# A change to a kernel

A Trainium2 kernel in Tile. Each change is traced through the code before it is run; then its result is given, and at the end why.

## The inputs

From the reference program:

~~~python
D_MODEL = 1024
BATCH = 1
SEQ = 1024
DEPTH = 2
CHUNK = 64
N_AB = (DEPTH + 1) // 2
N_C = DEPTH // 2
RMS_EPS = 1e-6
RG_WIDTH = D_MODEL
RG_BLOCKS = 16
RG_BLOCK = RG_WIDTH // RG_BLOCKS
RG_CONV = 4
RG_C = 8.0
HG_HEADS = 8
HG_DK = D_MODEL // HG_HEADS
HG_DV = D_MODEL // HG_HEADS
HG_KW = HG_HEADS * HG_DK
HG_VW = HG_HEADS * HG_DV
AB_SPLITS = (RG_WIDTH, RG_WIDTH, HG_KW, HG_KW, HG_VW, HG_VW)
AB_IN = sum(AB_SPLITS)
AB_OUT = RG_WIDTH + HG_VW
RW_HEAD = 64
RW_HEADS = D_MODEL // RW_HEAD
RW_WIDTH = RW_HEADS * RW_HEAD
RW_DECAY_LORA = 64
RW_AAA_LORA = 64
RW_GN_EPS = 64e-5
kernel_name = "hybrid_rglru_hgrn2_rwkv7_trunk"
_first_inputs = setup_inputs
_narrow_inputs = setup_inputs
~~~

The reference program's inputs, by name, type and shape:

~~~text
x: float32 [1, 1024, 1024]
pre_norm: float32 [2, 1024]
post_norm: float32 [2, 1024]
ab_w_in: float32 [1, 1024, 6144]
ab_w_out: float32 [1, 2048, 1024]
rg_conv_w: float32 [1, 4, 1024]
rg_conv_b: float32 [1, 1024]
rg_w_a: float32 [1, 16, 64, 64]
rg_b_a: float32 [1, 1024]
rg_w_x: float32 [1, 16, 64, 64]
rg_b_x: float32 [1, 1024]
rg_lambda: float32 [1, 1024]
hg_lower_bounds: float32 [3, 1024]
hg_out_norm: float32 [1, 128]
rw_mu: float32 [1, 6, 1024]
rw_w_in: float32 [1, 4, 1024, 1024]
rw_w_out: float32 [1, 1024, 1024]
rw_w0: float32 [1, 1024]
rw_w1: float32 [1, 1024, 64]
rw_w2: float32 [1, 64, 1024]
rw_a0: float32 [1, 1024]
rw_a1: float32 [1, 1024, 64]
rw_a2: float32 [1, 64, 1024]
rw_k_k: float32 [1, 1024]
rw_k_a: float32 [1, 1024]
rw_r_k: float32 [1, 16, 64]
rw_ln_w: float32 [1, 1024]
rw_ln_b: float32 [1, 1024]
~~~

## The kernel

This version passes the check below. Parts that the changes do not touch are left out, as marked.

~~~python
from contextlib import ExitStack
import concourse.bass as bass
import concourse.tile as tile
from concourse import mybir
from concourse.masks import make_identity
F32 = mybir.dt.float32
F32R = mybir.dt.float32r
U8 = mybir.dt.uint8
AF = mybir.ActivationFunctionType
ALU = mybir.AluOpType
AX = mybir.AxisListType
PSUM = bass.MemoryType.PSUM
DRAM = bass.MemoryType.DRAM
P = 128
S = 1024
D = 1024
KT = D // P
HALF = 512
EPS = 1e-6
GN_EPS = 64e-5
KAPPA = 0.6065306597126334
VECS = ["pre0", "pre1", "cw0", "cw1", "cw2", "cw3", "cb", "ba", "bx", "lam", "lb0", "lb1", "lb2",
        "mu0", "mu1", "mu2", "mu3", "mu4", "mu5", "w0", "a0", "kk", "ka", "rk"]
VIDX = {n: i * KT for i, n in enumerate(VECS)}
NV = len(VECS) * KT
class Steps:
    def __init__(self, gen, parts):
        self.gen, self.parts = gen, parts
    def __iter__(self):
        return self
    def __next__(self):
        return next(self.gen)
class Net:
    def __init__(self, tc, ctx, a, out):
        self.tc, self.nc, self.ctx, self.a, self.out = tc, tc.nc, ctx, a, out
        self.const = ctx.enter_context(tc.tile_pool(name="const", bufs=1))
        self.dram = ctx.enter_context(tc.tile_pool(name="dram", bufs=1, space=DRAM))
# ... lines 38 to 44 stand in the diff
        self.pss = self.psx.enter_context(self.pool("pss", 4, space=PSUM))
        self.dps = lambda: self.psd.tile([P, HALF], F32, name="mm")
        self.consts()
        self.mgd = [self.dram.tile([P, S], F32, name=f"mgd{k}") for k in range(2 * KT)]
        self.x1d = self.dram.tile([S, D], F32, name="x1d")
    def run(self, until=9):
        self.layer0()
        if until == 0:
            self.psx.close()
            return
        self.u1ctx = ExitStack()
        self.u1pool = self.u1ctx.enter_context(self.pool("u1", KT, side="right"))
        self.earlyx = ExitStack()
# ... lines 58 to 64 stand in the diff
            self.u1ctx.close()
            self.psx.close()
            return
        self.layer1_proj()
    def pool(self, name, bufs, **kw):
        return self.tc.tile_pool(name=name, bufs=bufs, reuse_waits="tile", **kw)
# ... lines 71 to 80 left out
    def v(self, name, e):
        i = VIDX[name] + e
        return self.vec[:, i:i + 1]
# ... lines 84 to 101 left out
        self.order, self.queue = list(units), []
    def load_unit(self, first=False):
        nc, i = self.nc, self.order.pop(0)
        parts = []
        for h in range(2):
            w = self.wp.tile([P, 1024], F32, name="w", bufs=2)
            nc.sync.dma_start(out=w, in_=self.a["W"][i, :, h * 1024:(h + 1) * 1024])
            hi = self.wp.tile([P, 1024], F32R, name="wh")
            nc.scalar.copy(hi, w)
            lo = self.wp.tile([P, 1024], F32R, name="wl")
# ... lines 112 to 114 left out
    def unit(self):
        if not self.queue:
            self.queue.append(self.load_unit())
        w = self.queue.pop(0)
        if self.order and not self.queue:
            self.queue.append(self.load_unit())
        return w
    def split(self, x, hi, lo, eng=None):
        self.nc.scalar.copy(hi, x)
        (eng or self.nc.vector).tensor_sub(lo, x, hi.bitcast(F32))
    def dense_t2(self, w, e, uh, ul, th):
        nc = self.nc
        ps = self.psd.tile([P, HALF], F32, name="mm")
        for k in range(KT):
            wh, wl = w[k // 4]
            c = k % 4 * 256 + e * P
            a, b = uh[th][k], ul[th][k]
            nc.tensor.matmul(ps, lhsT=wh[:, c:c + P], rhs=a, start=(k == 0), stop=False)
            nc.tensor.matmul(ps, lhsT=wh[:, c:c + P], rhs=b, start=False, stop=False)
            nc.tensor.matmul(ps, lhsT=wl[:, c:c + P], rhs=a, start=False, stop=(k == KT - 1))
            if k % 4 == 3:
                yield
        return ps
    def dense_t(self, *args):
        g = self.dense_t2(*args)
        try:
            while True:
                next(g)
        except StopIteration as e:
            return e.value
    def dense_n(self, w, uh, ul, tt):
        nc = self.nc
        ps = self.dps()[:, 0:256]
        sl = slice(tt % 4 * P, (tt % 4 + 1) * P)
# ... lines 149 to 156 left out
    def rstd(self, pool, ss, n, scale, eps):
        nc = self.nc
        r = pool.tile([P, n], F32, name="rstd")
        nc.gpsimd.tensor_scalar(r, ss, scale, eps, ALU.mult, ALU.add)
        nc.gpsimd.tensor_tensor(r, r, self.mhalf[:, 0:n], ALU.pow)
        return r
    def rstd2(self, pool, ss, n, scale, eps):
        nc = self.nc
        v, r, t = (pool.tile([P, n], F32, name=f"{k}{n}") for k in ("rv", "rr", "rt"))
        nc.vector.tensor_scalar(v, ss, scale, eps, ALU.mult, ALU.add)
        nc.scalar.activation(r, v, AF.Sqrt)
        nc.vector.reciprocal(r, r)
        nc.vector.tensor_mul(t, r, r)
        nc.vector.scalar_tensor_tensor(t, t, -0.5, v, ALU.mult, ALU.mult)
        nc.vector.scalar_tensor_tensor(r, t, 1.5, r, ALU.add, ALU.mult)
        return r
    def norm_rows(self, pool, x, sq):
        nc = self.nc
        ss = pool.tile([P, 1], F32, name="ss")
        nc.scalar.activation(sq, x, AF.Square, accum_out=ss)
        return self.rstd(pool, ss, 1, 1.0 / D, EPS)
    def layer0(self):
        tc, nc, a = self.tc, self.nc, self.a
        with ExitStack() as cx:
            uh, ul = ([[self.mx.tile([P, HALF], F32R, name=f"x{n}{th}") for _ in range(KT)] for th in range(2)] for n in "hl")
            rgk = cx.enter_context(self.pool("rgk", 1))
            with ExitStack() as c2:
# ... lines 184 to 187 left out
                with ExitStack() as c3:
# ... lines 189 to 199 left out
                    for tt, x in enumerate(xs):
# ... lines 201 to 203 left out
                        th, sl = tt // 4, slice(tt % 4 * P, (tt % 4 + 1) * P)
# ... lines 205 to 241 left out
        ps = self.pss.tile([P, HALF], F32, name="sm")
        self.tc.cur_priority += 100000
        for _ in range(n):
# ... lines 245 to 277 left out
    def hgrn_dense(self, c, big, uh, ul, trees):
        nc = self.nc
        self.gates, self.slot = set(), 0
        for j in range(4):
            V, G = ([big.tile([P, 4, 256], F32, name=name, bufs=n) for _ in range(2)] for name, n in (("V", 3), ("G", 2)))
# ... lines 283 to 317 left out
                    K = hp.tile([P, HALF], F32, name="K", bufs=4)
# ... lines 319 to 335 left out
    def advance(self, gens):
        self.slot += 1
        for g in gens[:2 if self.slot % 2 == 0 else 1]:
            if next(g, True) is not None:
                gens.remove(g)
    def hgrn_half(self, hp, stp, th, j, tr, st, diag, lev):
# ... lines 342 to 359 left out
        bc = lambda x, *shape: x.broadcast_to([P, *shape])
# ... lines 361 to 369 left out
        for i, (Q, F, K, V, G, row) in enumerate(tr):
# ... lines 371 to 442 left out
        KN, po, prev, OG = [], [], [], []
        for Q, F, K, V, G, row in tr:
# ... lines 445 to 452 left out
        for i, (Q, F, K, V, G, row) in enumerate(tr):
# ... lines 454 to 470 left out
        for i, (Q, F, K, V, G, row) in enumerate(tr):
            po.append(self.pss.tile([P, 4, P], F32, name="sm"))
# ... lines 473 to 489 left out
        for i, (Q, F, K, V, G, row) in enumerate(tr):
# ... lines 491 to 512 left out
    def rglru(self, cx, uh, ul):
# ... lines 514 to 544 left out
        for j in range(4):
# ... lines 546 to 582 left out
            TT = rp.tile([P, 4, HALF], F32, name="T", bufs=1)
            for i, (e, th, xc, gr) in enumerate(inst):
                T = TT[:, i]
# ... lines 586 to 599 left out
    def out0(self, cx):
        tc, nc, a = self.tc, self.nc, self.a
        up = self.u1pool
        order = [2, 3, 0, 1]
        mp = self.mx
        rp = cx.enter_context(self.pool("rows", 1))
        self.mt, self.rt, self.mixt = rp, ("xr", 3), "mix"
# ... lines 607 to 609 left out
        for th in range(2):
# ... lines 611 to 626 left out
            Y = [rp.tile([P, D], F32, name="Y", bufs=4) for _ in range(4)]
            ss = rp.tile([P, 4, 2], F32, name="ss4", bufs=2)
            for dh in range(2):
                ps = [self.pss.tile([P, HALF], F32, name="sm") if dh else self.psd.tile([P, HALF], F32, name="mm") for _ in range(4)]
                for gi, kg in enumerate(order):
# ... lines 632 to 635 left out
                    for i, (k4, t4) in enumerate(steps):
                        k = kg * 4 + k4
                        (wh, wl), c = w[k4 // 2], k4 % 2 * 512
                        first, last = gi == 0 and k4 == 0, gi == 3 and k4 == 3
                        h, l = wh[:, c:c + 512], wl[:, c:c + 512]
                        sl = slice(t4 * P, (t4 + 1) * P)
# ... lines 642 to 644 left out
                        if last:
                            ds = slice(dh * HALF, (dh + 1) * HALF)
                            sq = rp.tile([P, HALF], F32, name="sq1")
                            nc.scalar.activation(sq, ps[t4], AF.Square, accum_out=ss[:, t4, dh:dh + 1])
                            nc.vector.tensor_mul(Y[t4][:, ds], ps[t4], post[:, ds])
                            if dh == 1:
                                if t4 == 0:
                                    finish = self.finish(rp, th, Y, ss)
                                next(finish)
                        if i % 4 == 3:
                            if (th, dh) == (1, 1) and gi > 1:
                                next(early)
                            elif (dh, gi) != (1, 3):
                                next(finish, None)
            if th == 0:
                early = self.mix_parts(mp, 0, 0)
                r0 = early.parts
        lora = self.lora(0)
        r1 = self.mix_parts(mp, 0, 1)
        self.rmix = ((r0[0], r1.parts[0]), (r0[1], r1.parts[1]))
# ... lines 665 to 671 stand in the diff
        for _ in finish:
            next(lora, None)
        for _ in lora:
            pass
        for _ in range(KT):
            next(r1)
    def finish(self, rp, th, Y, ss):
        nc, a = self.nc, self.a
        for t4 in range(4):
            tt = th * 4 + t4
            y = Y[t4]
            s1 = rp.tile([P, 1], F32, name="s1", bufs=2)
            nc.gpsimd.tensor_add(s1, ss[:, t4, 0:1], ss[:, t4, 1:2])
            r = self.rstd(rp, s1, 1, 1.0 / D, EPS)
            s2 = rp.tile([P, 2], F32, name="s2", bufs=2)
            for dh in range(2):
                ds = slice(dh * HALF, (dh + 1) * HALF)
                x = rp.tile([P, HALF], F32, name="xr", bufs=3)
                nc.sync.dma_start(out=x, in_=a["x"][tt * P:(tt + 1) * P, ds])
                nc.vector.scalar_tensor_tensor(y[:, ds], y[:, ds], r, x, ALU.mult, ALU.add)
                sq = rp.tile([P, HALF], F32, name="sq1")
                nc.scalar.activation(sq, y[:, ds], AF.Square, accum_out=s2[:, dh:dh + 1])
            nc.sync.dma_start(out=self.x1d[tt * P:(tt + 1) * P, :], in_=y)
            s1 = rp.tile([P, 1], F32, name="s1", bufs=2)
            nc.gpsimd.tensor_add(s1, s2[:, 0:1], s2[:, 1:2])
            r = self.rstd(rp, s1, 1, 1.0 / D, EPS)
            nc.vector.tensor_scalar(y, y, r, None, ALU.mult)
            yield
        for k in range(KT):
            ps = self.pss.tile([P, HALF], F32, name="sm")
            for t4 in range(4):
                nc.tensor.transpose(ps[:, t4 * P:(t4 + 1) * P], Y[t4][:, k * P:(k + 1) * P], self.ident)
# ... lines 704 to 714 stand in the diff
        o = 1 + th * HALF
        u, sh = self.ut[k][:, o:o + HALF], self.ut[k][:, o - 1:o - 1 + HALF]
        nc.scalar.mul(out, u, self.omu[:, p * KT + k:p * KT + k + 1])
        nc.vector.scalar_tensor_tensor(out, sh, self.v(f"mu{p}", k), out, ALU.mult, ALU.add)
    def mix_parts(self, mp, p, th, eng=None):
        parts = [], []
        def steps():
            for k in range(KT):
                for x, n in zip(parts, "hl"):
                    x.append(mp.tile([P, HALF], F32R, name=f"x{n}{th}"))
                m = self.mt.tile([P, HALF], F32, name="mix", tag=self.mixt, bufs=2)
                self.mix(p, k, th, m)
                self.split(m, parts[0][k], parts[1][k], eng[k % len(eng)] if isinstance(eng, tuple) else eng)
                yield
        return Steps(steps(), parts)
    def mixes(self, mp, p, th, eng=None):
        hi = [mp.tile([P, HALF], F32R, name=f"xh{th}") for _ in range(KT)]
        lo = [mp.tile([P, HALF], F32R, name=f"xl{th}") for _ in range(KT)]
        for k in range(KT):
            m = self.mt.tile([P, HALF], F32, name="mix", tag=self.mixt, bufs=2)
            self.mix(p, k, th, m)
            self.split(m, hi[k], lo[k], eng)
        return hi, lo
# ... lines 738 to 740 left out
        self.l1 = [[c.tile([P, KT, P], F32R, name=f"l1{n}{i}", bufs=1) for n in "hl"] for i in range(2)]
# ... lines 742 to 753 left out
    def lora(self, th):
        nc = self.nc
        sl, o = slice(th * HALF, (th + 1) * HALF), 1 + th * HALF
        ps = self.pss.tile([P, HALF], F32, name="sm")
        for k in range(KT):
            uh, ul = (self.mt.tile([P, 1 + HALF], F32R, name=f"u{n}", bufs=2) for n in "hl")
# ... lines 760 to 771 left out
    def lora_parts(self, th, x):
        sl = slice(th * HALF, (th + 1) * HALF)
        for i in range(2):
            r, r2 = slice(64 * i, 64 * i + 64), slice(64 - 64 * i, 128 - 64 * i)
            hi = self.LT[i][r, sl]
            self.nc.scalar.copy(hi, x[r])
            self.nc.vector.tensor_sub(self.LT[i][r2, sl], x[r], hi.bitcast(F32))
    def layer1_consts(self):
# ... lines 780 to 784 left out
        nc.vector.tensor_scalar(self.omu, self.vec[:, mu0:mu0 + 6 * KT], -1.0, 1.0, ALU.mult, ALU.add)
        cols = lambda n: self.vec[:, VIDX[n]:VIDX[n] + KT]
        self.hw0, self.ha0, self.hka, self.omka = (c.tile([P, KT], F32, name=n) for n in ("hw0", "ha0", "hka", "omka"))
        nc.vector.tensor_scalar(self.hw0, cols("w0"), 0.5, None, ALU.mult)
        nc.vector.tensor_scalar(self.ha0, cols("a0"), 0.5, None, ALU.mult)
        nc.vector.tensor_scalar(self.hka, cols("ka"), 0.5, None, ALU.mult)
        nc.vector.tensor_scalar(self.omka, cols("ka"), -0.5, 1.0, ALU.mult, ALU.add)
    def layer1_proj(self):
        tc, nc, a = self.tc, self.nc, self.a
        dt = lambda n, s: self.dram.tile(s, F32, name=n)
# ... lines 795 to 797 left out
        self.wd = [dt(f"wd{i}", [16, 64, 64]) for i in range(16)]
        self.ddd = dt("ddd", [8, 16, 8, 16])
        self.ytd = [dt(f"ytd{i}", [P, HALF]) for i in range(16)]
# ... lines 801 to 815 stand in the diff
                    for i in range(2):
                        r, r2 = slice(64 * i, 64 * i + 64), slice(64 - 64 * i, 128 - 64 * i)
                        nc.gpsimd.tensor_copy(self.l2h[i][r], l2[r])
# ... lines 819 to 886 stand in the diff
            for th in range(2):
                for j in (a, a + 1):
                    if th == 0:
                        w[j] = self.unit()
                    for tt in range(4 * th, 4 * th + 4):
                        piece(w[j], hi, lo, j, tt)
                        yield
    def vpiece(self, w, hi, lo, j, tt):
        nc = self.nc
        ps = self.dense_n(w, hi, lo, tt)
# ... lines 897 to 903 stand in the diff
        nc.sync.dma_start(out=self.vd[rs, :, cs], in_=vo)
    def gpiece(self, w, hi, lo, j, tt):
        nc = self.nc
        ps = self.dense_n(w, hi, lo, tt)
        rs, cs = slice(tt * P, (tt + 1) * P), slice(j * 256, (j + 1) * 256)
        o = self.mt.tile([P, 2, 256], F32, name="vg", tag=self.vgt, bufs=self.vgb)[:, 0]
# ... lines 910 to 918 stand in the diff
        def dps():
            self.nd += 1
            return self.bank("pd" if self.nd % 2 else "pe")
# ... lines 922 to 1003 stand in the diff
                break
            if next(self.solves[0], True) is not None:
                self.solves.pop(0)
        for g in self.merges[:2]:
# ... lines 1008 to 1014 stand in the diff
    def solve_pairs(self, i):
        for _ in zip(self.invert(i), self.invert(i + 1)):
            yield
        self.merges += [self.merge(ch) for ch in range(4 * i, 4 * i + 8)]
    def output_weight(self, dh, i):
        nc = self.nc
        w = self.wp.tile([P, 1024], F32, name="w", bufs=2)
        nc.gpsimd.dma_start(out=w, in_=self.a["W"][48 + i // 2 * 2 + dh, :, i % 2 * 1024:(i % 2 + 1) * 1024])
        for q in range(2):
            hi = self.mp.tile([P, HALF], F32R, name=f"xh{dh}")
# ... lines 1025 to 1031 stand in the diff
        cs = slice(th * 8, (th + 1) * 8)
# ... lines 1033 to 1038 stand in the diff
        pa = self.pss.tile([P, HALF], F32, name="l")
        nc.tensor.matmul(pa, lhsT=self.l2h[1][:, es], rhs=LT[1][:, sl], start=True, stop=False)
        nc.tensor.matmul(pa, lhsT=self.l2l[64:128, es], rhs=LT[1][64:128, sl], start=False, stop=True)
        SG, IC = t("SG"), t("IC")
        nc.scalar.activation(SG, pw, AF.Tanh, scale=0.5, bias=self.hw0[:, e:e + 1])
        nc.scalar.activation(IC, pa, AF.Tanh, scale=0.5, bias=self.ha0[:, e:e + 1])
        KP = t("KP")
        nc.scalar.activation(KP, IC, AF.Identity, scale=self.hka[:, e:e + 1], bias=self.omka[:, e:e + 1])
# ... lines 1047 to 1076 stand in the diff
        ps = self.pss.tile([P, 8, 64], F32, name="s")
        for c in range(8):
            for h in range(2):
                hs = slice(64 * h, 64 * h + 64)
# ... lines 1081 to 1087 stand in the diff
            for h in range(2):
                hs = slice(64 * h, 64 * h + 64)
# ... lines 1090 to 1107 stand in the diff
            nc.tensor.transpose(ps[:, q, :], T[32:64, q * P:(q + 1) * P], self.ident[32:64, 32:64])
        for th in range(2):
            nc.scalar.copy(self.bon[:, 4 * th:4 * th + 4], ps[:, :, 16 * th:16 * th + 16].rearrange("p q (h e) -> p q h e", e=KT))
        D = T[0:32]
        nc.vector.reciprocal(D, D)
        nc.vector.tensor_scalar(D, D, 1e24, 0.5, ALU.min, ALU.mult)
        for th in range(2):
            for ci in range(8):
                nc.sync.dma_start(out=self.ddd[ci, :, 4 * th:4 * th + 4, :],
                                  in_=D[16 * th:16 * th + 16].rearrange("p (a c t) -> p a c t", c=8, t=16)[:, :, ci, :])
    def invert_consts(self):
# ... lines 1119 to 1122 left out
        self.D = iv.tile([P, 8, 16], F32, name="D", bufs=1)
# ... lines 1124 to 1130 left out
    def invert(self, g):
# ... lines 1132 to 1141 left out
        for q in range(2):
            D = self.D[:, 2 * g + q:2 * g + q + 1, :].broadcast_to([P, 16, 16])
# ... lines 1144 to 1165 left out
    def merge(self, ch):
        nc = self.nc
        W = self.im.tile([P, KT, 64], F32, name="W16", bufs=2)
# ... lines 1169 to 1180 left out
        X = self.im.tile([P, KT, 64], F32, name="X16", bufs=1)
        nc.vector.transpose(X.rearrange("p e t -> p (e t)"), W.rearrange("p e t -> p (e t)"))
        yield
        ps = self.bank("pi").rearrange("p (e t) -> p e t", t=64)
# ... lines 1185 to 1190 left out
        ps = self.bank("pi").rearrange("p (e t) -> p e t", t=64)
# ... lines 1192 to 1202 left out
        ps = self.bank("pi").rearrange("p (e t) -> p e t", t=64)
# ... lines 1204 to 1211 left out
        ps = self.bank("pi").rearrange("p (e t) -> p e t", t=64)
# ... lines 1213 to 1245 left out
    def bank(self, name):
        tag, n = self.BANKS[name]
        return self.psb.tile([P, HALF], F32, name=name, tag=tag, bufs=n)
    def values(self, ch):
        nc = self.nc
        SV = self.SV[ch] = self.cc[ch % 2].tile([P, 2, KT, 64], F32, name="SV")
        for h in range(2):
            o = 64 - 64 * h
            nc.sync.dma_start(out=SV[o:o + 64, h].rearrange("p e v -> p (e v)"),
                              in_=self.vd[ch * 64:(ch + 1) * 64, 0, h * HALF:(h + 1) * HALF])
        while ch not in self.done:
            self.background(8)
        YT = self.YTc[ch] = self.cc[ch % 2].tile([P, KT, 64], F32, name="YTc")
        nc.sync.dma_start(out=YT.rearrange("p e t -> p (e t)"), in_=self.ytd[ch])
    def gram(self, ch):
        nc = self.nc
        GM = self.cc[ch % 2].tile([P, 2, KT, P], F32, name="GM")
        for h in range(2):
            hs = slice(64 * h, 64 * h + 64)
            nc.sync.dma_start(out=GM[hs, h], in_=self.ard[ch, hs])
        BK = self.big.tile([P, KT, P], F32, name="BK")
        nc.sync.dma_start(out=BK, in_=self.bkd[ch])
        RB = self.cc[ch % 2].tile([P, KT, 64], F32, name="RB")
        bc = lambda x, n: x.rearrange("p (o t) -> p o t", o=1).broadcast_to([n, 4, x.shape[-1]])
        yield
        for eg in range(2):
            ps = [self.bank("pg").rearrange("p (q t) -> p q t", t=P) for _ in range(2)]
            for q in range(4):
                for h in range(2):
                    hs = slice(64 * h, 64 * h + 64)
                    nc.tensor.matmul(ps[h][:, q, :], lhsT=BK[hs, eg * 4 + q, :], rhs=GM[hs, h, eg * 4 + q, :],
                                     start=True, stop=True)
            for h in range(2):
                es = slice(eg * 4, eg * 4 + 4)
                b, k = slice(64 * h, 64 * h + 64), slice(64 - 64 * h, 128 - 64 * h)
                nc.vector.tensor_mul(GM[k, h, es, :], ps[h][k], bc(self.gm[k, :], 64))
                nc.vector.tensor_mul(RB[b, es, :], ps[h][b, :, 64:128], bc(self.gm[b, 64:128], 64))
            yield
        BS = self.big.tile([P, KT, P], F32, name="BS", tag="BS")
        eg_ = self.egc[:, ch, :].rearrange("p (e o) -> p e o", o=1).broadcast_to([P, KT, P])
        nc.gpsimd.tensor_mul(BS, BK, eg_)
        NK = self.cc[ch % 2].tile([P, KT, P], F32, name="NK")
        for eg in range(2):
            ps = self.bank("pt").rearrange("p (q t) -> p q t", t=P)
            for q in range(4):
                nc.tensor.transpose(ps[:, q, :], BS[:, eg * 4 + q, :], self.ident)
            nc.scalar.copy(NK[:, eg * 4:eg * 4 + 4, :], ps)
        self.G[ch] = GM, RB, NK
    def chain(self, ch):
        nc = self.nc
        GM, RB, NK = self.G.pop(ch)
        SV, YT = self.SV.pop(ch), self.YTc.pop(ch)
# ... lines 1298 to 1300 left out
        ps = pv(self.bank("pc"))
# ... lines 1302 to 1305 left out
        py = pv(self.bank("py"))
        for e, h in eh:
            nc.tensor.matmul(py[H[h], e, :], lhsT=GM[:, h, e, 64:128], rhs=SV[:, h, e, :], start=(e == 0), stop=False,
                             skip_group_check=True)
# ... lines 1310 to 1315 left out
        ps = pv(self.bank("pc"))
        for e, h in eh:
            nc.tensor.matmul(ps[H[h], e, :], lhsT=YT[H[h], e, :], rhs=B[H[h], e, :], start=True, stop=True)
        for h in range(2):
            (nc.scalar.copy if h else nc.vector.tensor_copy)(SV[H[h], h], ps[H[h]])
        yield
        if ch < 15:
            ps = pv(self.bank("pc"))
            for e, h in eh:
                nc.tensor.matmul(ps[H[h], e, :], lhsT=NK[:, e, H[h]], rhs=SV[:, h, e, :], start=True, stop=True)
            for h in range(2):
                nc.vector.tensor_add(self.SV[ch + 1][H[h], h], ps[H[h]], se[H[h]])
        yield
        for e, h in eh:
            nc.tensor.matmul(py[H[h], e, :], lhsT=RB[H[h], e, :], rhs=SV[H[h], h, e, :], start=False, stop=(e == KT - 1),
# ... lines 1331 to 1348 stand in the diff
            hs = slice(64 * h, 64 * h + 64)
            src = (slice(ch * 64, (ch + 1) * 64), slice(h * HALF, (h + 1) * HALF))
            nc.sync.dma_start(out=V[hs], in_=self.vd[src[0], 1, src[1]])
            nc.sync.dma_start(out=G[hs], in_=self.gd[src])
# ... lines 1353 to 1384 stand in the diff
        nc.sync.dma_start(out=x1, in_=self.x1d[sl, :])
        for dh in range(2):
            ds = slice(dh * HALF, (dh + 1) * HALF)
            po = self.bank("po")
            for k in range(KT):
                h, l = self.W[k, dh]
# ... lines 1391 to 1415 stand in the diff
    f = {k: np.asarray(v) for k, v in inputs.items()}
    w_in = f["ab_w_in"][0].reshape(KT, P, 24, 256).transpose(2, 1, 0, 3).reshape(24, P, 2048)
    w_out0 = f["ab_w_out"][0].reshape(4, 4, P, 2, 512).transpose(0, 3, 2, 1, 4).reshape(8, P, 2048)
    rw = f["rw_w_in"][0]
    vg = rw[2:].reshape(2, D, KT, 2, 64).transpose(0, 1, 3, 2, 4).reshape(2, D, D)
    rw = np.concatenate([rw[:2], vg], axis=0)
    rw = rw.reshape(4, KT, P, 4, 256).transpose(0, 3, 2, 1, 4).reshape(16, P, 2048)
    w_out1 = f["rw_w_out"][0].reshape(4, 2, 2, 64, D).transpose(0, 2, 1, 3, 4).reshape(D, D)
    w_out1 = w_out1.reshape(2, 4, P, 2, 512).transpose(0, 3, 2, 1, 4).reshape(4, P, 2048)
    W = np.concatenate([w_in, w_out0, rw, w_out1], axis=0)
    src = {"pre0": f["pre_norm"][0], "pre1": f["pre_norm"][1], "cb": f["rg_conv_b"][0], "ba": f["rg_b_a"][0],
           "bx": f["rg_b_x"][0], "lam": f["rg_lambda"][0], "w0": f["rw_w0"][0], "a0": f["rw_a0"][0],
           "kk": f["rw_k_k"][0], "ka": f["rw_k_a"][0], "rk": f["rw_r_k"][0].reshape(-1)}
# ... lines 1429 to 1457 left out
~~~

## The check

Each version is built for the chip and then run in the instruction-level simulator with its race detector on. The run must end, and the outputs must be finite and agree with the reference within bounds. A version can fail by a data race, a semaphore race, a deadlock, NaN or inf, wrong values, a read of memory that it has not written, or a refusal by the build. The simulator fills memory that was never written with NaN and refuses most reads of bytes that still belong to an earlier tile. Tile gives a tile its slot at its first write; tiles of one tag take their slots in the order in which the code first writes them, while other ready work may be reordered; a deadlock over slots is found when the kernel is built.

## Change 1, to the kernel above

~~~diff
--- before.py
+++ after.py
@@ -38,7 +38,7 @@
         self.weights([b + j for j in range(3) for b in (16, 8, 12, 20)] + [11, 15, 19, 23]
                      + [b + j for j in range(4) for b in (0, 4)]
                      + [24 + kg * 2 + dh for th in range(2) for dh in range(2) for kg in (2, 3, 0, 1)]
-                     + list(range(32, 48)))
+                     + list(range(32, 40)) + list(range(44, 48)) + list(range(40, 44)))
         self.mx = ctx.enter_context(self.pool("mx", KT))
         self.psx = ExitStack()
         self.psd = self.psx.enter_context(self.pool("psd", 4, space=PSUM))
@@ -58,7 +58,7 @@
         self.early = self.earlyx.enter_context(self.pool("early", 1, side="right"))
         self.layer1_consts()
         self.lora_consts()
-        self.rd = self.dram.tile([KT, P, S], F32, name="rd")
+        self.rkd = [self.dram.tile([KT, P, S], F32, name=f"{n}d") for n in "rk"]
         with ExitStack() as cx:
             self.out0(cx)
         if until == 1:
@@ -665,7 +665,7 @@
         self.rw = [self.unit(), self.unit()]
         for j in range(2):
             for e2 in range(2):
-                for _ in self.receptance(self.rw[j], j, 0, e2):
+                for _ in self.channels(self.rw[j], 0, self.rmix, j, 0, e2):
                     for _ in range(1 if j == 0 else 2):
                         next(finish, None)
                     next(lora, None)
@@ -704,11 +704,11 @@
             o = 1 + th * HALF
             nc.scalar.mul(self.ut[k][:, o:o + HALF], ps, self.v("pre1", k))
             yield
-    def receptance(self, w, j, th, e2):
-        ps = yield from self.dense_t2(w, e2, *self.rmix, th)
+    def channels(self, w, i, parts, j, th, e2):
+        ps = yield from self.dense_t2(w, e2, *parts, th)
         o = self.mt.tile([P, HALF], F32, name="r", tag=self.rt[0], bufs=self.rt[1])
         self.nc.scalar.copy(o, ps)
-        self.nc.sync.dma_start(out=self.rd[2 * j + e2, :, th * HALF:(th + 1) * HALF], in_=o)
+        self.nc.sync.dma_start(out=self.rkd[i][2 * j + e2, :, th * HALF:(th + 1) * HALF], in_=o)
         yield
     def mix(self, p, k, th, out):
         nc = self.nc
@@ -801,15 +801,17 @@
         self.vd = dt("vd", [S, 2, D])
         self.gd = dt("gd", [S, D])
         both = lambda x, y: ((x[0], y[0]), (x[1], y[1]))
+        slots = [(j, th) for a in (0, 2) for th in range(2) for j in (a, a + 1)]
         with ExitStack() as cx:
             mp = self.mx
+            self.mt, self.rt, self.vgb, self.vgt = cx.enter_context(self.pool("mt", 2)), ("st", 3), 3, "st"
             with ExitStack() as c2:
                 lp = c2.enter_context(self.pool("lora", 1))
                 self.l2h = [lp.tile([P, D], F32R, name=f"l2h{i}") for i in range(2)]
                 self.l2l = lp.tile([P, D], F32R, name="l2l")
                 self.LT = [lp.tile([P, S], F32R, name=f"LT{i}") for i in range(2)]
                 with ExitStack() as c3:
-                    self.mt, self.rt = c3.enter_context(self.pool("mt", 2)), ("r", 2)
+                    mt, self.mt = self.mt, c3.enter_context(self.pool("lt", 2))
                     self.zero_blocks(self.mt)
                     l2 = self.mt.tile([P, D], F32, name="l2", bufs=1)
                     nc.sync.dma_start(out=l2, in_=a["lora2"])
@@ -819,68 +821,74 @@
                         nc.gpsimd.tensor_copy(self.l2h[i][r2], l2[r])
                         nc.gpsimd.tensor_sub(self.l2l[r], l2[r], self.l2h[i][r].bitcast(F32))
                     self.lora_parts(0, self.LT0)
+                    lt, self.mt = self.mt, mt
                     for j in range(2):
                         for e2 in range(2):
-                            for _ in self.receptance(self.rw[j], j, 1, e2):
+                            for _ in self.channels(self.rw[j], 0, self.rmix, j, 1, e2):
                                 pass
+                    self.mt = lt
                     for _ in self.lora(1):
                         pass
-                    k0 = self.mix_parts(mp, 1, 0)
-                    for j in (2, 3):
-                        w = self.unit()
-                        for th in range(2):
-                            for e2 in range(2):
-                                for _ in self.receptance(w, j, th, e2):
-                                    if (j, th) == (3, 1):
-                                        next(k0, None), next(k0, None)
-                    for _ in k0:
-                        pass
-                    hi, lo = both(k0.parts, self.mixes(mp, 1, 1))
+                    self.mt = mt
                 self.psx.close()
                 self.earlyx.close()
                 with ExitStack() as c3:
-                    kp = c3.enter_context(self.pool("kp", 2))
-                    sel = kp.tile([P, 120], F32, name="SQ", bufs=1)
-                    nc.gpsimd.memset(sel, 0.0)
-                    for h in range(2):
-                        nc.gpsimd.memset(sel[64 * h:64 * h + 64, 56 + 8 * h:57 + 8 * h], 1.0)
-                    self.sel = kp.tile([P, 120], F32R, name="sel", bufs=1)
-                    nc.gpsimd.tensor_copy(self.sel, sel)
-                    cst = kp.tile([P, 8, 64], F32, name="cst", bufs=1)
-                    nc.gpsimd.memset(cst, 1.0)
-                    nc.gpsimd.memset(cst[:, :, 0:1], 0.0)
-                    self.cst = cst
                     self.psd = c3.enter_context(self.pool("psd2", 3, space=PSUM))
                     self.pss = c3.enter_context(self.pool("pss2", 2, space=PSUM))
-                    self.nb = self.pss.tile([64, HALF], F32, name="n", bufs=1)
+                    k0, k1, g0, g1, v0, v1 = (self.mix_parts(mp, p, th, e) for p, e in
+                                              ((1, (nc.gpsimd, None)), (3, nc.gpsimd), (2, nc.gpsimd)) for th in range(2))
+                    for j, th in slots[4:]:
+                        if th == 0:
+                            self.rw.append(self.unit())
+                        for e2 in range(2):
+                            for _ in self.channels(self.rw[j], 0, self.rmix, j, th, e2):
+                                if th == 1:
+                                    next(k0, None)
+                    for _ in k0:
+                        pass
+                    kp = c3.enter_context(self.pool("kp", 2))
+                    self.prep_consts(kp)
+                    order = [(2 * j + e2, th) for j, th in slots for e2 in range(2)]
                     run = []
-                    advance = lambda: [g for g in run if next(g, True) is None]
-                    order = [(j, th) for j in range(2) for th in range(2)] + [(2, 0), (3, 0), (2, 1), (3, 1)]
-                    w, self.mt, self.vgb, self.vgt = {}, kp, 2, "AB"
-                    self.mixt = "KK"
-                    v0, v1 = (self.mix_parts(mp, 2, th, (nc.gpsimd, nc.gpsimd, None)) for th in range(2))
-                    for j, th in order:
+                    def advance(new):
+                        if new and order:
+                            run.append(self.prep(kp, *order.pop(0)))
+                        run[:] = [g for g in run if next(g, True) is None]
+                    kmix, w, n = both(k0.parts, k1.parts), {}, 0
+                    for j, th in slots:
                         if j not in w:
                             w[j] = self.unit()
                         for e2 in range(2):
-                            e = 2 * j + e2
-                            pk = []
-                            run.append(self.prep(kp, e, th, pk))
-                            next(run[-1])
-                            pk.append(self.dense_t(w[j], e2, hi, lo, th))
-                            run = advance()
-                            if j > 1 and th == 1:
-                                next(v0), next(v0)
-                    vh, vl = both(v0.parts, v1.parts)
-                    vg = self.pieces(self.vpiece, vh, vl)
-                    for i in range(6):
-                        run = advance()
-                        self.vgt = ("AB", "R", "KP")[i // 2]
-                        next(vg)
-                        next(v1, None)
-                        if i < 4:
-                            next(v1, None)
-            self.chain_phase(cx, mp, vg, 32 - 6)
+                            for i, _ in enumerate(self.channels(w[j], 1, kmix, j, th, e2)):
+                                if n < 4:
+                                    next(k1, None)
+                            if n > 3:
+                                advance(n % 2 == 0)
+                            if n > 11:
+                                next(g0), next(g0)
+                            n += 1
+                    gg = self.pieces(self.gpiece, *both(g0.parts, g1.parts))
+                    for n in range(32):
+                        if n < 8:
+                            next(g1)
+                        next(gg)
+                        advance(n % 3 == 0)
+                        if n > 23:
+                            next(v0)
+                    while run:
+                        advance(False)
+            self.chain_phase(cx, mp, self.pieces(self.vpiece, *both(v0.parts, v1.parts)), v1)
+    def prep_consts(self, kp):
+        nc = self.nc
+        self.sel = kp.tile([P, 120], F32, name="sel", bufs=1)
+        nc.gpsimd.memset(self.sel, 0.0)
+        for h in range(2):
+            nc.gpsimd.memset(self.sel[64 * h:64 * h + 64, 56 + 8 * h:57 + 8 * h], 1.0)
+        cst = kp.tile([P, 8, 64], mybir.dt.bfloat16, name="cst", bufs=1)
+        nc.gpsimd.memset(cst, 1.0)
+        nc.gpsimd.memset(cst[:, :, 0:1], 0.0)
+        self.cst = cst
+        self.nb = self.pss.tile([64, HALF], F32, name="n", bufs=1)
     def pieces(self, piece, hi, lo):
         for a in (0, 2):
             w = {}
@@ -897,7 +905,11 @@
         rs, cs = slice(tt * P, (tt + 1) * P), slice(j * 256, (j + 1) * 256)
         vo = self.mt.tile([P, 2, 256], F32, name="vg", tag=self.vgt, bufs=self.vgb)
         o, vb = vo[:, 0], vo[:, 1]
-        nc.scalar.copy(o, ps)
+        m = self.mt.tile([P, 4], F32, name="vm")
+        g3 = lambda x: x.rearrange("p (g v) -> p g v", v=64)
+        nc.vector.tensor_reduce(m, g3(ps), AX.X, ALU.add)
+        nc.vector.scalar_tensor_tensor(g3(o), m.rearrange("p (g o) -> p g o", o=1).broadcast_to([P, 4, 64]), -1.0 / 64, g3(ps),
+                                       ALU.mult, ALU.add)
         for g in range(4):
             gs = slice(g * 64, (g + 1) * 64)
             nc.scalar.mul(vb[:, gs], ps[:, gs], self.bon[:, tt, j // 2, (j % 2) * 4 + g:(j % 2) * 4 + g + 1])
@@ -910,9 +922,8 @@
         nc.scalar.activation(o, ps, AF.Sigmoid)
         nc.vector.tensor_mul(o, ps, o)
         nc.sync.dma_start(out=self.gd[rs, cs], in_=o)
-    def chain_phase(self, cx, mp, vg, n):
+    def chain_phase(self, cx, mp, vg, v1):
         nc, a = self.nc, self.a
-        both = lambda x, y: ((x[0], y[0]), (x[1], y[1]))
         self.mp = mp
         self.psb = cx.enter_context(self.pool("psb", 1, space=PSUM))
         self.nd = 0
@@ -922,82 +933,75 @@
         self.dps = dps
         self.big = big = cx.enter_context(self.pool("cb", 1))
         self.cc = [cx.enter_context(self.pool("cc0", 1))]
-        self.mt, self.vgb, self.vgt = cx.enter_context(self.pool("mt2", 2)), 3, "vg"
-        self.mixt = "mix"
         self.im = cx.enter_context(self.pool("im", 2))
         ivx = ExitStack()
         self.iv = ivx.enter_context(self.pool("iv", 2))
         self.invert_consts()
         self.merges, self.loaded, self.done = [], [], set()
         self.solves = [self.solve_pairs(i) for i in (0, 2)]
-        self.SV, self.YTc, self.G, self.Y, self.yd = {}, {}, {}, {}, [self.dram.tile([P, HALF], F32, name=f"yd{i}") for i in range(16)]
-        g0, g1 = (self.mix_parts(mp, 3, th, nc.gpsimd) for th in range(2))
-        for i in range(n):
+        self.SV, self.YTc, self.G, self.Y = {}, {}, {}, {}
+        for n in range(24):
+            if n < 8:
+                next(v1)
             next(vg)
-            self.background(2)
-            if i >= n - 8:
-                next(g0)
+            self.background(3)
+            if n == 7:
+                self.u1ctx.close()
+                self.cc.append(cx.enter_context(self.pool("cc1", 1, side="right")))
+        self.W = {}
         self.chain_consts()
         self.values(0)
         nc.gpsimd.memset(self.SV[0][0:64, 0], 0.0)
         nc.gpsimd.memset(self.SV[0][64:128, 1], 0.0)
         for _ in self.gram(0):
             pass
-        self.dps = lambda: self.bank("po")
-        def output():
-            for tt in range(8):
-                yield from self.project(tt)
-        self.fill = self.pieces(self.gpiece, *both(g0.parts, g1.parts))
+        self.fill = [vg]
+        def fill():
+            while self.fill:
+                if next(self.fill[0], True) is None:
+                    return
+                self.fill.pop(0)
         for ch in range(16):
             gr = iter(())
-            if ch == 8:
+            if ch == 2:
                 while self.solves:
                     self.background(8)
                 ivx.close()
                 self.gp = cx.enter_context(self.pool("gp", 2))
                 self.output_consts()
-                self.W = {}
-            if ch == 9:
-                self.turn(0)
-                self.turn(1)
-                for _ in self.fill:
-                    pass
-                self.fill = output()
-            if 0 < ch < 15:
+                self.dps = lambda: self.bank("po")
+            if ch < 15:
                 self.values(ch + 1)
                 gr = self.gram(ch + 1)
             steps = self.chain(ch)
             for i in range(5):
-                with self.tc.high_priority(offset=100) if ch >= 14 else ExitStack():
+                with self.tc.high_priority(offset=100):
                     if next(steps, True) is not None:
                         break
-                self.background(2)
-                if ch == 0 and i < 2:
-                    for _ in range(4):
-                        next(g1)
-                if ch == 0 and i == 1:
-                    self.u1ctx.close()
-                    self.cc.append(cx.enter_context(self.pool("cc1", 1, side="right")))
-                    self.values(1)
-                    gr = self.gram(1)
-                with self.tc.high_priority(offset=100) if ch >= 14 else ExitStack():
-                    next(gr, None)
-                if i < 3 or ch % 2 == 0 or ch > 8:
-                    next(self.fill, None)
-                if ch == 8 and i < 2:
-                    self.norm(i)
-                if ch == 8:
-                    self.output_weight(0, i)
-                if ch == 9 and i < 2:
-                    self.output_weight(1, 2 * i)
-                    self.output_weight(1, 2 * i + 1)
+                self.background(4 if ch < 2 else 2)
+                next(gr, None)
+                fill()
+                if ch < 2:
+                    fill()
+                    if i < 4:
+                        self.output_weight(ch, i)
+                if ch > 2 and i == 1 or ch == 2 and i == 0:
+                    self.norm(ch - 1 if ch > 2 else 0)
+                if ch == 2 and i == 1:
+                    self.turn(0)
+                    self.norm(1)
+                if i == 3 and ch > 1:
+                    self.turn(ch - 1)
+                    if ch % 2 == 0:
+                        self.fill.append(self.project(ch // 2 - 1, self.yh, self.yl))
             for _ in gr:
                 pass
         with self.tc.high_priority(offset=400):
             self.norm(15)
             self.turn(15)
-        for _ in self.fill:
-            pass
+        self.fill.append(self.project(7, self.yh, self.yl))
+        while self.fill:
+            fill()
     def background(self, n):
         for _ in range(n):
             if not self.solves:
@@ -1008,7 +1012,7 @@
             if g not in self.loaded:
                 self.loaded.append(g)
                 next(g)
-        for _ in range(2):
+        for _ in range(3):
             if self.merges and next(self.merges[0], True) is not None:
                 self.merges.pop(0)
                 break
@@ -1025,7 +1029,7 @@
             lo = self.mp.tile([P, HALF], F32R, name=f"xl{dh}")
             self.split(w[:, q * HALF:(q + 1) * HALF], hi, lo, nc.gpsimd)
             self.W[2 * i + q, dh] = hi, lo
-    def prep(self, kp, e, th, pk):
+    def prep(self, kp, e, th):
         nc = self.nc
         LT, cst = self.LT, self.cst
         sl = slice(th * HALF, (th + 1) * HALF)
@@ -1033,6 +1037,9 @@
         es = slice(e * P, (e + 1) * P)
         t = lambda n, **kw: kp.tile([P, HALF], F32, name=n, **kw)
         c3 = lambda x: x.rearrange("p (c t) -> p c t", t=64)
+        R, K = t("R"), t("K")
+        nc.sync.dma_start(out=K, in_=self.rkd[1][e, :, sl])
+        nc.sync.dma_start(out=R, in_=self.rkd[0][e, :, sl])
         pw = self.pss.tile([P, HALF], F32, name="l")
         nc.tensor.matmul(pw, lhsT=self.l2h[0][:, es], rhs=LT[0][:, sl], start=True, stop=False)
         nc.tensor.matmul(pw, lhsT=self.l2l[0:64, es], rhs=LT[0][0:64, sl], start=False, stop=True)
@@ -1047,30 +1054,27 @@
         GC = t("GC")
         nc.vector.tensor_scalar(SG, SG, 1.0, None, ALU.add)
         nc.vector.tensor_tensor_scan(GC, cst.rearrange("p c t -> p (c t)"), SG, 0.0, ALU.mult, ALU.add)
-        R = t("R")
-        nc.sync.dma_start(out=R, in_=self.rd[e, :, sl])
         E1 = kp.tile([P, 8, 65], F32, name="E1")
         nc.gpsimd.memset(E1[:, :, 0:1], 1.0)
         nc.scalar.activation(E1[:, :, 1:65], c3(GC), AF.Exp, scale=-KAPPA / 2)
         E2 = SG
         nc.scalar.activation(E2, GC, AF.Exp, scale=KAPPA / 2)
-        AR = kp.tile([P, 8, P], F32, name="AR", bufs=2)
+        AR = kp.tile([P, 8, P], F32, name="AR")
         nc.gpsimd.tensor_mul(AR[:, :, 64:128], c3(R), E1[:, :, 1:65])
         nc.gpsimd.tensor_copy(self.egc[:, cs, e], E1[:, :, 64])
         yield
-        pk, = pk
-        KK, SQ = t("KK"), t("SQ", bufs=1)
-        nc.vector.tensor_mul(KP, KP, pk)
-        nc.scalar.activation(SQ, pk, AF.Square, scale=self.v("kk", e))
-        nc.scalar.mul(KK, pk, self.v("kk", e))
-        self.head_sums(kp, e, th, 0, SQ)
+        nc.vector.tensor_mul(KP, KP, K)
+        SQ, KK = AR[:, :, 0:64], K
+        nc.scalar.activation(SQ, c3(K), AF.Square, scale=self.v("kk", e))
+        nc.scalar.mul(KK, K, self.v("kk", e))
+        self.head_sums(e, th, 0, SQ)
         nc.vector.scalar_tensor_tensor(IC, IC, 1.0, KK, ALU.add, ALU.mult)
         BT = IC
         nc.vector.tensor_mul(BT, IC, E2)
-        nc.vector.scalar_tensor_tensor(AR[:, :, 0:64], c3(KK), -1.0, E1[:, :, 0:64], ALU.mult, ALU.mult)
         RK = R
         nc.vector.scalar_tensor_tensor(RK, R, self.v("rk", e), KP, ALU.mult, ALU.mult)
-        self.head_sums(kp, e, th, 1, RK)
+        self.head_sums(e, th, 1, c3(RK))
+        nc.vector.scalar_tensor_tensor(AR[:, :, 0:64], c3(KK), -1.0, E1[:, :, 0:64], ALU.mult, ALU.mult)
         KTt = GC
         nc.gpsimd.tensor_mul(KTt, KP, E2)
         yield
@@ -1081,7 +1085,7 @@
                 nc.tensor.matmul(ps[hs, c, :], lhsT=c3(BT)[hs, c, :], rhs=AR[hs, c, 0:64], start=True, stop=True)
         if (e, th) == (KT - 1, 1):
             self.norms(kp)
-        AB = kp.tile([P, 8, 64], F32, name="AB")
+        AB = c3(SG)
         nc.scalar.copy(AB, ps)
         nc.sync.dma_start(out=self.ard[cs, :, e, :].rearrange("c p t -> p c t"), in_=AR)
         for x, o in ((BT, (0, 64)), (KTt, (64, 0))):
@@ -1090,18 +1094,13 @@
                 nc.sync.dma_start(out=self.bkd[cs, hs, e, o[h]:o[h] + 64].rearrange("c p t -> p c t"), in_=c3(x)[hs])
         for h in range(2):
             nc.sync.dma_start(out=self.abf[cs, 8 * h + e].rearrange("c s t -> s c t"), in_=AB[64 * h:64 * h + 64])
-    def head_sums(self, kp, e, th, i, x):
-        nc = self.nc
-        hi, lo = (kp.tile([P, HALF], F32R, name=f"s{n}", bufs=1) for n in "hl")
-        self.split(x, hi, lo)
+    def head_sums(self, e, th, i, x):
         c = 56 - 32 * i - 16 * th - e
-        for p in (hi, lo):
-            nc.tensor.matmul(self.nb, lhsT=self.sel[:, c:c + 64], rhs=p,
-                             start=((th, e, i) == (0, 0, 0) and p is hi), stop=((th, e, i) == (1, KT - 1, 1) and p is lo),
-                             skip_group_check=True)
+        self.nc.tensor.matmul(self.nb, lhsT=self.sel[:, c:c + 64], rhs=x, start=((th, e, i) == (0, 0, 0)),
+                              stop=((th, e, i) == (1, KT - 1, 1)), skip_group_check=True)
     def norms(self, kp):
         nc = self.nc
-        T = kp.tile([64, HALF], F32, name="SQ", bufs=1)
+        T = kp.tile([64, HALF], F32, name="T", tag="K")
         nc.scalar.copy(T, self.nb)
         ps = self.pss.tile([P, 4, 32], F32, name="s")
         for q in range(4):
@@ -1331,18 +1330,13 @@
                              skip_group_check=True)
         y = self.cc[ch % 2].tile([P, HALF], F32, name="B")
         nc.scalar.copy(y, py.rearrange("p e v -> p (e v)"))
-        if ch < 15:
-            nc.sync.dma_start(out=self.yd[ch], in_=y)
-        self.last = y
+        self.Y[ch] = y
         yield
     def norm(self, ch):
         nc, gp = self.nc, self.gp
         g3 = lambda x: x.rearrange("p (g v) -> p g v", v=64)
         bc = lambda x: x.rearrange("p (g o) -> p g o", o=1).broadcast_to([P, KT, 64])
-        y = self.last
-        if ch < 15:
-            y = gp.tile([P, HALF], F32, name="yn")
-            nc.sync.dma_start(out=y, in_=self.yd[ch])
+        y = self.Y[ch]
         V = gp.tile([P, HALF], F32, name="V1")
         G = gp.tile([P, HALF], F32, name="G1")
         for h in range(2):
@@ -1353,32 +1347,27 @@
         nc.gpsimd.tensor_add(V, V, self.lnb)
         nc.gpsimd.tensor_mul(V, V, G)
         nc.gpsimd.tensor_mul(G, G, self.lnw)
-        m = gp.tile([P, KT], F32, name="m8")
-        nc.vector.tensor_reduce(m, g3(y), AX.X, ALU.add)
-        nc.vector.scalar_tensor_tensor(g3(y), bc(m), -1.0 / 64, g3(y), ALU.mult, ALU.add)
         sq = gp.tile([P, HALF], F32, name="sq2", bufs=1)
         nc.scalar.activation(sq, y, AF.Square)
         va = gp.tile([P, KT], F32, name="va")
         nc.vector.tensor_reduce(va, g3(sq), AX.X, ALU.add)
         nc.vector.tensor_mul(y, y, G)
-        r = self.rstd2(gp, va, KT, 1.0 / 64, GN_EPS)
+        r = self.rstd(gp, va, KT, 1.0 / 64, GN_EPS)
         nc.vector.tensor_mul(g3(y), g3(y), bc(r))
         nc.vector.tensor_add(y, y, V)
-        self.Y[ch] = y
     def turn(self, ch):
         nc, y, p = self.nc, self.Y.pop(ch), ch % 2
         if p == 0:
             self.yh = self.wp.tile([P, KT, P], F32R, name="yh", tag="wh")
             self.yl = self.wp.tile([P, KT, P], F32R, name="yl", tag="wl")
-        ps = self.bank("pq" if ch < 12 else "pe")
+        ps = self.bank("pq")
         for q in range(4):
             nc.tensor.transpose(ps[:, q * P:(q + 1) * P], y[:, q * P:(q + 1) * P], self.ident)
         T = slice(64 * p, 64 * p + 64)
         self.split(ps.rearrange("p (k t) -> p k t", t=64), self.yh[:, :, T], self.yl[:, :, T])
-    def project(self, tt):
+    def project(self, tt, yh, yl):
         nc, gp = self.nc, self.gp
         sl = slice(tt * P, (tt + 1) * P)
-        yh, yl = self.yh, self.yl
         ss = gp.tile([P, 2], F32, name="ss2")
         o = self.wp.tile([P, D], F32, name="o", tag="wh")
         x1 = self.wp.tile([P, D], F32, name="x1", tag="wl")
@@ -1391,25 +1380,17 @@
                 nc.tensor.matmul(po, lhsT=yh[:, k, :], rhs=h, start=(k == 0), stop=False)
                 nc.tensor.matmul(po, lhsT=yh[:, k, :], rhs=l, start=False, stop=False)
                 nc.tensor.matmul(po, lhsT=yl[:, k, :], rhs=h, start=False, stop=(k == KT - 1))
-                if k == 3:
-                    if tt < 7 and (tt, dh) != (6, 1):
-                        self.norm(2 * tt + 2 + dh)
-                    if tt < 7 and dh == 1:
-                        self.turn(2 * tt + 2)
+                if k % 2 == 1:
                     yield
             nc.scalar.activation(o[:, ds], po, AF.Square, accum_out=ss[:, dh:dh + 1])
             nc.vector.tensor_mul(o[:, ds], po, self.post[:, ds])
-            if dh == 0:
-                yield
         s1 = gp.tile([P, 1], F32, name="s1")
-        nc.vector.tensor_add(s1, ss[:, 0:1], ss[:, 1:2])
-        r = self.rstd2(gp, s1, 1, 1.0 / D, EPS)
+        nc.gpsimd.tensor_add(s1, ss[:, 0:1], ss[:, 1:2])
+        r = self.rstd(gp, s1, 1, 1.0 / D, EPS)
         for dh in range(2):
             ds = slice(dh * HALF, (dh + 1) * HALF)
             nc.vector.scalar_tensor_tensor(x1[:, ds], o[:, ds], r, x1[:, ds], ALU.mult, ALU.add)
             nc.sync.dma_start(out=self.out[sl, ds], in_=x1[:, ds])
-        if tt < 6:
-            self.turn(2 * tt + 3)
         yield
 def pack(inputs):
     import numpy as np
~~~

### Trace

1. The hunks in order.
 - Weight order: W units run 32–39, then 44–47, then 40–43.
 - `rd` becomes the list `rkd`, one DRAM tile for r and one for k. `receptance` becomes `channels` with an index and parts.
 - `layer1_proj`: pool `mt` moves to `cx` (tag "st", 3 bufs). Lora scratch becomes `lt`. The r, k, g and prep schedule is new.
 - `prep_consts`: `sel` in F32, `cst` in bfloat16, PSUM tile `nb`.
 - `vpiece` centres o. `chain_phase` has a new schedule, with norm, turn and project from chunk 2.
 - `prep` loads K and R from DRAM; SQ lives in AR and AB in SG. `head_sums` is one F32 matmul. `norms` uses tag "K".
 - y stays in SBUF under tag "B". `norm` drops the mean and uses `rstd`. `project` takes yh, yl.

2. Weights against consumers. `rw` is packed as r, k, v, g: units 32–35, 36–39, 40–43, 44–47. The code calls `unit()` for rw[0], rw[1], then rw[2], rw[3] at slots (2,0) and (3,0), then four for k, four in `pieces` for `gpiece`, four in `pieces` for `vpiece`. That is r, k, g, v, the new order. Mix indices 1, 3, 2 for k, g, v match.

3. The mx slots: tags xh0, xl0, xh1, xl1, with 8 each. Is any tile rewritten while an old one still has a reader later in the code? `slots` is (0,0),(1,0),(0,1),(1,1),(2,0),(3,0),(2,1),(3,1).
 - k0 advances only at th==1 of slots[4:], after the last th=0 read of r. `channels` yields three times, so 4×3 = 12 calls cover 8 steps.
 - k1 advances at n<4 (th=0 passes of k), 12 calls, finished before n=4 reads th 1.
 - g0 gets two steps at n=12..15, exactly 8. The last th=0 read of k is at n=11.
 - g1 takes n=0..7 of the g loop; pieces n=0..7 read th 0 and n=8 is the first th 1.
 - v0 takes n=24..31, where pieces are th 1 of a=2.
 - v1 takes the first 8 trips of the chain-phase loop, while v pieces 0..7 read th 0.
 All generators give exactly 8 yields, so no bare `next` ends early.

4. `u1ctx.close()` at n == 7 follows the eighth `next(v1)`, the last read of `ut`. `early` was closed before it, so the right side unwinds in order and `cc1` takes the room. `values(1)` at ch=0 uses `cc[1]`, which exists by then.

5. Prep counts. New preps start at n=4,6,...,14 (6), then at n%3==0: 0,3,...,27 (10). That is 16, the length of `order`; n=30 finds it empty. Stages are three: the last starts at n=27 and ends at n=29. `prep` number m reads `rkd[1]` of slot-pass m, written at pass m; number 0 starts after pass 4. Writers precede readers in code, and Tile orders the DRAM accesses. All of `rkd[0]` is written before the k loop.

6. In-place aliases in `prep`. `SQ = AR[:, :, 0:64]` is read by `head_sums` before the `scalar_tensor_tensor` that overwrites it, which now follows. KP is multiplied by K and SQ is formed before `KK = K` is scaled. E2 is SG; both its readers (BT, KTt) are in stage 2, and AB overwrites SG in stage 3. R is read into AR by GpSimd in stage 1 before RK overwrites it. Tile orders each pair.

7. PSUM in that phase: psd2 "mm" 3, pss2 "l" 2, "s" 2, "n" 1, eight banks. `nb` starts at (0,0,0), the first prep, and stops at (1,7,1), the last. Column c runs from 56 down to 56-32-16-7 = 1, so c+64 lies within 120. The Trainium skill says a first matmul clears the bits of its whole bank; `nb` owns its bank, and every matmul covers 64×512.

8. The `head_sums` operands: F32 with F32, rhs `[128, 8, 64]` with a stride, out `[64, 512]`. Element counts agree at 512. Does the builder accept differing ranks? No printed line decides this; the data order is the same either way, so values are right if it builds.

9. bfloat16 `cst` holds only 0 and 1, exact; the scan output is F32. `T` with tag "K" is [64, 512], the same 2 KiB, and it follows the last K.

10. Centring in `vpiece`. The bonus uses raw `ps`; o is v minus its mean over each 64-group. The chain is linear in v and acts alike on every value column from a zero state, so y has zero mean over each head and removing the mean in `norm` is equivalent. `bon` is written by `norms` in the last prep, before any `vpiece`. The reduction reads one PSUM input, and the subtraction reads m from SBUF and ps from PSUM, which is within the one-PSUM-input rule.

11. `norm` uses `self.rstd(gp, va, KT, ...)`, reading `mhalf[:, 0:8]`. The width of `mhalf` is in left-out lines, so this stays open. Its operands are SBUF, legal for GpSimd.

12. Fill order. `vg` has 24 pieces done before the chunks and 8 more at two per body of ch=0. The passing code called `output_weight(0, i)` unguarded at ch 8, needing i=0..3 only, so the chain has four bodies. Thus `vg` is finished by ch=0, i=3. Weights for dh=0 (xh0) go in at ch=0 after v's th-0 reads; dh=1 at ch=1 after the th-1 reads. `dps` changes at ch=2 with no dense piece left.

13. y's slot: tag "B" in `cc[ch % 2]`, one buffer. In steady state norm(ch-1) and turn(ch-1) are inside chain ch, before chain ch+1 uses that slot. At the start, Y[0] is read by norm(0) at ch=2, i=0 and turn(0) at i=1, after chain 2's first step has been traced. If chain 2's hidden `B` shares the tag, its write waits for turn(0). Does turn(0) wait for chain 2? It needs norm(0) (vd, gd, gp), wh/wl slots freed by finished weights, and a "pq" bank. The only path back is a "pq" tag shared with "pc" or "py"; BANKS is left out. gram(3) and the merges do not depend on chain 2. No cycle is shown.

14. Turns and projects. turn(0), turn(1) end at ch=2; project(0) is appended after. turn(13) at ch=14 gives project(6); turn(14) at ch=15, turn(15) after, then project(7). norm runs for every chunk 0..15 once. yh, yl are passed by argument, so a project that lags (9 steps against 8 fills per two chunks) still reads its own tiles, and tag order only makes later yh tiles wait for earlier projects.

15. Space: kp loses SQ, sl/sh, KK and AB, about 12 KiB, and gains K (4 KiB); mt adds about 10 KiB there and replaces mt2 later. Growth is small.

16. Weighing: no printed line yields a fault. The riskiest new access is B at chunk 2 over Y[0], whose readers need nothing printed from chain 2. Behind it stand the operand rank in `head_sums` and the width of `mhalf`, both undecided by printed code. The forecast is a pass, with a deadlock or a build refusal as the alternatives.

Verdict before the run: it passes the check (chance of passing: 68 in 100).

### Result

The version passed the check. It also gave the right result on a Trainium2 chip.

## Why change 1 passed

A near version read memory that it had not written, or went out of bounds:

~~~text
RuntimeError: Attempt to read data for sbuf tensor yh_18058 (id: 1991) accessed memory that's potentially conflicting with
  - o_16925 (line 1373, 
~~~

From that version to this one:

~~~diff
--- before.py
+++ after.py
@@ -39,5 +39,5 @@
                      + [b + j for j in range(4) for b in (0, 4)]
                      + [24 + kg * 2 + dh for th in range(2) for dh in range(2) for kg in (2, 3, 0, 1)]
-                     + list(range(32, 48)))
+                     + list(range(32, 40)) + list(range(44, 48)) + list(range(40, 44)))
         self.mx = ctx.enter_context(self.pool("mx", KT))
         self.psx = ExitStack()
@@ -945,5 +945,5 @@
                 next(v1)
             next(vg)
-            self.background(2)
+            self.background(3)
             if n == 7:
                 self.u1ctx.close()
@@ -994,5 +994,5 @@
                     self.turn(ch - 1)
                     if ch % 2 == 0:
-                        self.fill.append(self.project(ch // 2 - 1))
+                        self.fill.append(self.project(ch // 2 - 1, self.yh, self.yl))
             for _ in gr:
                 pass
@@ -1000,5 +1000,5 @@
             self.norm(15)
             self.turn(15)
-        self.fill.append(self.project(7))
+        self.fill.append(self.project(7, self.yh, self.yl))
         while self.fill:
             fill()
@@ -1013,5 +1013,5 @@
                 self.loaded.append(g)
                 next(g)
-        for _ in range(2):
+        for _ in range(3):
             if self.merges and next(self.merges[0], True) is not None:
                 self.merges.pop(0)
@@ -1366,8 +1366,7 @@
         T = slice(64 * p, 64 * p + 64)
         self.split(ps.rearrange("p (k t) -> p k t", t=64), self.yh[:, :, T], self.yl[:, :, T])
-    def project(self, tt):
+    def project(self, tt, yh, yl):
         nc, gp = self.nc, self.gp
         sl = slice(tt * P, (tt + 1) * P)
-        yh, yl = self.yh, self.yl
         ss = gp.tile([P, 2], F32, name="ss2")
         o = self.wp.tile([P, D], F32, name="o", tag="wh")
~~~

The fragile place is the link between a queued `project` and its `yh`, `yl` pair. `project` is a generator: its body runs at the first `next`, not when appended. It yields nine times: four per `dh` at `if k % 2 == 1`, then the final `yield`. From chunk 2, `fill()` runs once per body, so with four bodies two chunks give eight steps and the queue falls behind.

By that count project(0) starts at chunk 3, i=0; project(1) at 5, i=1; project(2) at 7, i=2; project(3) at 9, i=3, where `fill()` still precedes `turn`. project(4) starts at chunk 12, i=0, after turn(10) at chunk 11 rebound `self.yh`.

In the near version `yh, yl = self.yh, self.yl` ran at that point. It took the new tile, whose second 64 columns turn(11) writes only at chunk 12, i=3. The matmul reads all 128 columns through `yh[:, k, :]`. `o` shares tag "wh" with `yh`, which fits the message: a read of `yh_18058` conflicting with `o_16925`. That this is project(4) is likely; the message does not number it.

The passing version binds the pair at append with `self.project(ch // 2 - 1, self.yh, self.yl)`, after `turn(ch - 1)` has written the second half. The deciding rule is Python's generator timing in the code, plus the message's refusal.

The trace in hindsight. Step 14 decided it: tiles "passed by argument", with the correct 9 against 8, though it did not run the lag out to chunk 12.

False in step 14: "tag order only makes later yh tiles wait for earlier projects". `o` has tag "wh" too, so project(4)'s `o` also queues behind the later `yh` from turn(10).

False in step 15: "about 12 KiB". SQ 2, sl and sh 4, KK 4 and AB 4 make 14 KiB.

The pass settles the operand ranks in `head_sums`, the width of `mhalf`, and the absence of a slot deadlock at chunk 2. Steps 11 and 13 left these partly to left-out lines (`mhalf`, `BANKS`), and step 8 to an unknown builder rule.

To carry over. When a queued generator uses tiles held in attributes that later code rebinds, count its yields against the calls that drive it, and check whether the tiles are bound at append or at the first `next`.
